# The kernel's tail: the last column group of the gated PLE output is summed, gated and stored in three parts

A Trainium2 kernel in raw Bass, reviewed for correctness before it was run.

## The reference

~~~python
import jax, jax.numpy as jnp
from jax import lax
import numpy as np
D_MODEL = 2048
BATCH = 1
SEQ = 256
DEPTH = 1
PLE_DIM = 256
EPS = 1e-6
CONV_CH = D_MODEL // 4
CONV_WIDTH = 31
GLA_HEADS = 4
GLA_DV = D_MODEL // 16
GLA_DK = GLA_DV // 2
GLA_GATE_RANK = 16
GLA_TAU = 16.0
GLA_CHUNK = 64
MOBA_HEADS = 8
MOBA_HD = D_MODEL // 16
MOBA_BLOCK = 256
MOBA_TOPK = 3
MOBA_Q_CHUNK = 64
N_BRANCH = 3
FFN_DIM = ((8 * D_MODEL // 3 + 255) // 256) * 256
FFN_CONV_WIDTH = 3
IN_SIZES = (2 * CONV_CH,
            GLA_HEADS * GLA_DK,
            GLA_HEADS * GLA_DK,
            GLA_HEADS * GLA_DV,
            GLA_HEADS * GLA_DV,
            GLA_GATE_RANK,
            MOBA_HEADS * MOBA_HD,
            MOBA_HEADS * MOBA_HD,
            MOBA_HEADS * MOBA_HD)
IN_COLS = sum(IN_SIZES)
kernel_name = "hybrid_conformer_gla_moba_block"
def rms_norm(x, g):
    xf = x.astype(jnp.float32)
    y = xf * lax.rsqrt(jnp.mean(xf * xf, axis=-1, keepdims=True) + EPS)
    return (y * g.astype(jnp.float32)).astype(x.dtype)
def layer_norm(x, g, b):
    xf = x.astype(jnp.float32)
    mu = jnp.mean(xf, axis=-1, keepdims=True)
    xc = xf - mu
    y = xc * lax.rsqrt(jnp.mean(xc * xc, axis=-1, keepdims=True) + EPS)
    return (y * g.astype(jnp.float32) + b.astype(jnp.float32)).astype(x.dtype)
def causal_dwconv(x, w):
    k_w = w.shape[0]
    s = x.shape[1]
    xp = jnp.pad(x, ((0, 0), (k_w - 1, 0), (0, 0)))
    out = xp[:, k_w - 1:k_w - 1 + s] * w[k_w - 1]
    for j in range(k_w - 1):
        out = out + xp[:, j:j + s] * w[j]
    return out
def conformer_conv_branch(z_glu, conv_w, conv_b, ln_g, ln_b, w_o):
    val, gate = jnp.split(z_glu, 2, axis=-1)
    a = val * jax.nn.sigmoid(gate)
    a = causal_dwconv(a, conv_w) + conv_b
    a = jax.nn.silu(layer_norm(a, ln_g, ln_b))
    return a @ w_o
def gla_branch(q, k, v, r, a_low, w_a2, b_a, norm_g, w_o):
    b_sz, s, _ = q.shape
    n_c = s // GLA_CHUNK
    q = q.reshape(b_sz, s, GLA_HEADS, GLA_DK) * (GLA_DK ** -0.5)
    k = k.reshape(b_sz, s, GLA_HEADS, GLA_DK)
    v = v.reshape(b_sz, s, GLA_HEADS, GLA_DV)
    log_a = jax.nn.log_sigmoid((a_low @ w_a2 + b_a).astype(jnp.float32)) / GLA_TAU
    log_a = log_a.reshape(b_sz, s, GLA_HEADS, GLA_DK)
    def to_chunks(t):
        return t.reshape(b_sz, n_c, GLA_CHUNK, GLA_HEADS, -1).transpose(1, 0, 3, 2, 4).astype(jnp.float32)
    tri = jnp.tril(jnp.ones((GLA_CHUNK, GLA_CHUNK), dtype=bool))
    def step(state, xs):
        qc, kc, vc, lac = xs
        bc = jnp.cumsum(lac, axis=2)
        inter = jnp.einsum('bhtd,bhde->bhte', qc * jnp.exp(bc), state)
        diff = bc[:, :, :, None, :] - bc[:, :, None, :, :]
        decay = jnp.exp(jnp.where(tri[None, None, :, :, None], diff, -jnp.inf))
        attn = jnp.einsum('bhtd,bhsd,bhtsd->bhts', qc, kc, decay)
        intra = jnp.einsum('bhts,bhse->bhte', attn, vc)
        b_last = bc[:, :, -1, :]
        k_dec = kc * jnp.exp(b_last[:, :, None, :] - bc)
        state = state * jnp.exp(b_last)[..., None] + jnp.einsum('bhsd,bhse->bhde', k_dec, vc)
        return state, inter + intra
    state0 = jnp.zeros((b_sz, GLA_HEADS, GLA_DK, GLA_DV), jnp.float32)
    _, o = lax.scan(step, state0, (to_chunks(q), to_chunks(k), to_chunks(v), to_chunks(log_a)))
    o = o.transpose(1, 0, 3, 2, 4).reshape(b_sz, s, GLA_HEADS, GLA_DV).astype(v.dtype)
    o = rms_norm(o, norm_g) * jax.nn.silu(r.reshape(b_sz, s, GLA_HEADS, GLA_DV))
    return o.reshape(b_sz, s, GLA_HEADS * GLA_DV) @ w_o
def moba_branch(q, k, v, q_norm_g, k_norm_g, w_o):
    b_sz, s, _ = q.shape
    q = rms_norm(q.reshape(b_sz, s, MOBA_HEADS, MOBA_HD), q_norm_g).transpose(0, 2, 1, 3)
    k = rms_norm(k.reshape(b_sz, s, MOBA_HEADS, MOBA_HD), k_norm_g).transpose(0, 2, 1, 3)
    v = v.reshape(b_sz, s, MOBA_HEADS, MOBA_HD).transpose(0, 2, 1, 3)
    s_pad = -(-s // MOBA_BLOCK) * MOBA_BLOCK
    pad = ((0, 0), (0, 0), (0, s_pad - s), (0, 0))
    q, k, v = jnp.pad(q, pad), jnp.pad(k, pad), jnp.pad(v, pad)
    n_blk = s_pad // MOBA_BLOCK
    top_k = min(MOBA_TOPK, n_blk)
    kb = k.reshape(b_sz, MOBA_HEADS, n_blk, MOBA_BLOCK, MOBA_HD)
    vb = v.reshape(b_sz, MOBA_HEADS, n_blk, MOBA_BLOCK, MOBA_HD)
    k_mean = jnp.mean(kb.astype(jnp.float32), axis=3)
    n_q = s_pad // MOBA_Q_CHUNK
    q_chunks = q.reshape(b_sz, MOBA_HEADS, n_q, MOBA_Q_CHUNK, MOBA_HD).transpose(2, 0, 1, 3, 4)
    b_idx = jnp.arange(b_sz)[:, None, None, None]
    h_idx = jnp.arange(MOBA_HEADS)[None, :, None, None]
    scale = MOBA_HD ** -0.5
    def chunk(args):
        c, qc = args
        q_pos = c * MOBA_Q_CHUNK + jnp.arange(MOBA_Q_CHUNK)
        q_blk = q_pos // MOBA_BLOCK
        blk_s = jnp.einsum('bhqd,bhnd->bhqn', qc.astype(jnp.float32), k_mean)
        past = jnp.arange(n_blk)[None, :] < q_blk[:, None]
        blk_s = jnp.where(past, blk_s, -jnp.inf)
        top_val, top_idx = lax.top_k(blk_s, top_k)
        sel_ok = jnp.isfinite(top_val)
        k_sel = kb[b_idx, h_idx, top_idx]
        v_sel = vb[b_idx, h_idx, top_idx]
        s_sel = jnp.einsum('bhqd,bhqjkd->bhqjk', qc, k_sel).astype(jnp.float32) * scale
        s_sel = jnp.where(sel_ok[..., None], s_sel, -jnp.inf)
        s_sel = s_sel.reshape(b_sz, MOBA_HEADS, MOBA_Q_CHUNK, top_k * MOBA_BLOCK)
        own_start = (c * MOBA_Q_CHUNK // MOBA_BLOCK) * MOBA_BLOCK
        k_own = lax.dynamic_slice_in_dim(k, own_start, MOBA_BLOCK, axis=2)
        v_own = lax.dynamic_slice_in_dim(v, own_start, MOBA_BLOCK, axis=2)
        s_own = jnp.einsum('bhqd,bhkd->bhqk', qc, k_own).astype(jnp.float32) * scale
        k_pos = own_start + jnp.arange(MOBA_BLOCK)
        s_own = jnp.where(k_pos[None, :] <= q_pos[:, None], s_own, -jnp.inf)
        probs = jax.nn.softmax(jnp.concatenate([s_sel, s_own], axis=-1), axis=-1).astype(v.dtype)
        p_sel = probs[..., :top_k * MOBA_BLOCK].reshape(b_sz, MOBA_HEADS, MOBA_Q_CHUNK, top_k, MOBA_BLOCK)
        p_own = probs[..., top_k * MOBA_BLOCK:]
        return (jnp.einsum('bhqjk,bhqjkd->bhqd', p_sel, v_sel)
                + jnp.einsum('bhqk,bhkd->bhqd', p_own, v_own))
    o = lax.map(chunk, (jnp.arange(n_q), q_chunks))
    o = o.transpose(1, 0, 3, 2, 4).reshape(b_sz, s_pad, MOBA_HEADS * MOBA_HD)[:, :s]
    return o @ w_o
def setup_inputs(seed: int = 0) -> dict:
    key = jax.random.key(seed)
    ks = jax.random.split(key, 32)
    L, D, F = DEPTH, D_MODEL, FFN_DIM
    def w(k, shape, fan_in):
        return jax.random.normal(k, shape, jnp.float32) * (fan_in ** -0.5)
    def gain(k, shape):
        return 1.0 + 0.05 * jax.random.normal(k, shape, jnp.float32)
    def bias(k, shape):
        return 0.01 * jax.random.normal(k, shape, jnp.float32)
    return {
        "x": jax.random.normal(ks[0], (BATCH, SEQ, D), jnp.float32),
        "p": jax.random.normal(ks[1], (DEPTH, BATCH, SEQ, PLE_DIM), jnp.float32),
        "norm_mix_g": gain(ks[2], (L, D)),
        "w_in": w(ks[3], (L, D, IN_COLS), D),
        "conv_w": w(ks[4], (L, CONV_WIDTH, CONV_CH), CONV_WIDTH),
        "conv_b": bias(ks[5], (L, CONV_CH)),
        "conv_ln_g": gain(ks[6], (L, CONV_CH)),
        "conv_ln_b": bias(ks[7], (L, CONV_CH)),
        "w_conv_out": w(ks[8], (L, CONV_CH, D), CONV_CH),
        "gla_w_a2": w(ks[9], (L, GLA_GATE_RANK, GLA_HEADS * GLA_DK), GLA_GATE_RANK),
        "gla_b_a": bias(ks[10], (L, GLA_HEADS * GLA_DK)),
        "gla_norm_g": gain(ks[11], (L, GLA_DV)),
        "w_gla_out": w(ks[12], (L, GLA_HEADS * GLA_DV, D), GLA_HEADS * GLA_DV),
        "moba_q_norm_g": gain(ks[13], (L, MOBA_HD)),
        "moba_k_norm_g": gain(ks[14], (L, MOBA_HD)),
        "w_moba_out": w(ks[15], (L, MOBA_HEADS * MOBA_HD, D), MOBA_HEADS * MOBA_HD),
        "w_gate": w(ks[16], (L, D, N_BRANCH * D), D),
        "b_gate": bias(ks[17], (L, N_BRANCH * D)),
        "w_out": w(ks[18], (L, D, D), D),
        "norm_ffn_g": gain(ks[19], (L, D)),
        "w_up": w(ks[20], (L, D, 2 * F), D),
        "ffn_conv_w": w(ks[21], (L, FFN_CONV_WIDTH, 2 * F), FFN_CONV_WIDTH),
        "w_down": w(ks[22], (L, F, D), F),
        "norm_ple_g": gain(ks[23], (L, D)),
        "w_ple_gate": w(ks[24], (L, D, D), D),
        "w_ple": w(ks[25], (L, PLE_DIM, D), PLE_DIM),
    }
def reference(x, p, norm_mix_g, w_in, conv_w, conv_b, conv_ln_g, conv_ln_b, w_conv_out,
              gla_w_a2, gla_b_a, gla_norm_g, w_gla_out, moba_q_norm_g, moba_k_norm_g, w_moba_out,
              w_gate, b_gate, w_out, norm_ffn_g, w_up, ffn_conv_w, w_down,
              norm_ple_g, w_ple_gate, w_ple):
    b_sz, s, d = x.shape
    offsets = np.cumsum(IN_SIZES)[:-1].tolist()
    for i in range(DEPTH):
        h = rms_norm(x, norm_mix_g[i])
        z = h @ w_in[i]
        z_glu, gq, gk, gv, gr, ga, mq, mk, mv = jnp.split(z, offsets, axis=-1)
        y_a = conformer_conv_branch(z_glu, conv_w[i], conv_b[i], conv_ln_g[i], conv_ln_b[i], w_conv_out[i])
        y_b = gla_branch(gq, gk, gv, gr, ga, gla_w_a2[i], gla_b_a[i], gla_norm_g[i], w_gla_out[i])
        y_c = moba_branch(mq, mk, mv, moba_q_norm_g[i], moba_k_norm_g[i], w_moba_out[i])
        gates = jax.nn.sigmoid(h @ w_gate[i] + b_gate[i]).reshape(b_sz, s, N_BRANCH, d)
        merged = gates[:, :, 0] * y_a + gates[:, :, 1] * y_b + gates[:, :, 2] * y_c
        x = x + merged @ w_out[i]
        h = rms_norm(x, norm_ffn_g[i])
        u = causal_dwconv(h @ w_up[i], ffn_conv_w[i])
        u_g, u_v = jnp.split(u, 2, axis=-1)
        x = x + (jax.nn.silu(u_g) * u_v) @ w_down[i]
        g = jax.nn.sigmoid(rms_norm(x, norm_ple_g[i]) @ w_ple_gate[i])
        x = x + g * (p[i] @ w_ple[i])
    return x
_drawn_inputs = setup_inputs
def setup_inputs(seed=0):
    import zlib
    import numpy as np
    out = dict(_drawn_inputs(seed))
    spreads = {}
    factors = {'conv_b': 8.0,
     'conv_ln_g': 3.001,
     'conv_ln_b': 27.555,
     'gla_b_a': 22.222,
     'gla_norm_g': 3.374,
     'moba_q_norm_g': 8.0,
     'moba_k_norm_g': 8.0,
     'b_gate': 8.0,
     'norm_ple_g': 26.56}
    for name, (base, spread) in spreads.items():
        noise = np.random.default_rng([zlib.crc32(name.encode()), seed]).standard_normal(out[name].shape)
        drawn = base * np.exp(spread * noise) if base else spread * noise
        out[name] = __import__('jax').numpy.asarray(drawn.astype(out[name].dtype))
    for name, factor in factors.items():
        out[name] = (out[name] * factor).astype(out[name].dtype)
    return out
~~~

## The kernel before

This version passed the check below.

Parts that the change does not touch are left out, as marked.

~~~python
import numpy as np
import concourse.bass as bass
from concourse import mybir
F32 = mybir.dt.float32
F32R = mybir.dt.float32r
ALU = mybir.AluOpType
ACT = mybir.ActivationFunctionType
AX_X = mybir.AxisListType.X
P = 128
D = 2048
S = 256
TT = S // P
KD = D // P
EPS = 1e-6
CONV_CH = D // 4
TAPS = 31
GLA_HEADS, GLA_DK, GLA_DV, GLA_RANK, GLA_TAU, GLA_CHUNK = 4, 64, 128, 16, 16.0, 64
HEADS, HD = 8, 128
PLE = 256
FFN = 5632
FT = FFN // P
FFN_TAPS = 3
RING = 4
W = 512
CH = 1024
QD = 4
C_VAL, C_GATE, C_QK, C_GV, C_GR, C_GA, C_MQ, C_MK, C_MV = 0, 512, 1024, 1536, 2048, 2560, 2576, 3600, 4624
GROUPS = []
def _plan():
    c = 0
    for name, count, chunks in (("val", 1, 8), ("gate", 1, 8), ("qk", 1, 8), ("alow", 1, 2),
                                ("gv", 1, 8), ("gr", 1, 8), ("mq", 1, 8), ("mk", 1, 8),
                                ("mq2", 1, 8), ("mk2", 1, 8), ("mv", 2, 8), ("yA", 4, 2),
                                ("gA", 4, 8), ("yB", 4, 2), ("gB", 4, 8), ("yC", 4, 4),
                                ("gC", 4, 8), ("wout", 4, 8), ("ple", 4, 1)):
        for g in range(count):
            GROUPS.append((name, g, c, chunks))
            c += chunks
    return c
UP1 = _plan()
PAIRS1, PAIRS2 = 6, 5
K1, K2 = PAIRS1 * QD, PAIRS2 * QD
DOWN1 = UP1 + 16 * PAIRS1
UP2 = DOWN1 + 4 * K1 // 2
DOWN2 = UP2 + 16 * PAIRS2
PLEG = DOWN2 + 4 * K2 // 2
END = PLEG + 32
GROUP_AT = {}
for _n, (_name, _g, _c0, _k) in enumerate(GROUPS):
    for _j in range(_k):
        GROUP_AT[_c0 + _j] = (_name, _g, _j, _k, _n)
FIRST = {(name, g): c0 for name, g, c0, _ in GROUPS}
LAST = {(name, g): c0 + k - 1 for name, g, c0, k in GROUPS}
NUMBER = {(name, g): n for n, (name, g, _, _) in enumerate(GROUPS)}
N_STRAIGHT = len(GROUPS)
PAR = 10
GLU = 19
DECAY = 28
SILU_R = LAST["gr", 0] + 5
CONV_LN = 57
GLA = 70
MOBA = FIRST["yB", 0]
U_H = 0
U_A = U_H + 8
U_B = U_A + 1
U_C = U_B + 1
U_P = U_C + HEADS
U_M = U_P + 1
U_X1 = U_M + 4
U_F = U_X1 + 4
U_X2 = U_F + PAIRS1 + PAIRS2
R_MIX, R_CB, R_LG, R_LB, R_GLA, R_Q, R_K, R_FFN, R_PLE, R_ALL = 0, 16, 20, 24, 28, 29, 30, 31, 47, 63
START = 8
STAT_CONV = 8
MASKED = -1e30
def trunk(nc, x, p, norm_mix_g, w_in, conv_w, conv_b, conv_ln_g, conv_ln_b, w_conv_out,
          gla_w_a2, gla_b_a, gla_norm_g, w_gla_out, moba_q_norm_g, moba_k_norm_g, w_moba_out,
          w_gate, b_gate, w_out, norm_ffn_g, w_up, ffn_conv_w, w_down,
          norm_ple_g, w_ple_gate, w_ple, out):
    KB = 1024
    base = (nc.sbuf_base + KB - 1) // KB * KB
    top = [base]
# ... lines 83 to 93 left out
    h_hi, h_lo = h_both[:, :, 0, :], h_both[:, :, 1, :]
    xtok = new("xtok", [P, TT, D])
    full = new("full", [P, 2, QD, S])
    ms = new("ms", [P, 10])
# ... lines 98 to 160 left out
    f_lo = ar("f_lo", [P, K1, S], 44.5, F32R)
    ple = ar("ple", [P, TT, D], 68.5)
    gt2 = ar("gt2", [P, TT, W], 8.5)
    fin = ar("fin", [P, 2, TT, W], 36.5)
    psum = nc.alloc_psum_tensor("psum", [P, 8, 512], F32)
    acc = [psum[:, b:b + 2, :].rearrange("p b (j s) -> p (b j) s", j=2) for b in (0, 6)]
    fa = psum[:, 2:4, :]
    fb = psum[:, 4:6, :]
    wide = [psum[:, QD * i:QD * i + QD, :] for i in range(2)]
    def flat(t):
        return t[:].rearrange("p a b -> p (a b)")
    def sem(name):
        return nc.alloc_semaphore(name)
# ... lines 174 to 179 left out
    gain_landed, par_landed, p_landed = sem("gain_landed"), sem("par_landed"), sem("p_landed")
    out_landed = [sem("out_landed0"), sem("out_landed1")]
    consts = sem("consts")
    ms_ready, rs_ready = sem("ms_ready"), sem("rs_ready")
# ... lines 184 to 187 left out
    rx_ready = sem("rx_ready")
    glu_ready, glu_turned, glu_taken = sem("glu_ready"), sem("glu_turned"), sem("glu_taken")
    gqk_turned, gqk_ready = sem("gqk_turned"), sem("gqk_ready")
    gr_ready, gr_turned, gr_taken = sem("gr_ready"), sem("gr_turned"), sem("gr_taken")
    rs_spread, rb_ready = sem("rs_spread"), sem("rb_ready")
    act_step, dve_step, pool_step = sem("act_step"), sem("dve_step"), sem("pool_step")
    la_sums, la_abs, la_exp, la_ready = sem("la_sums"), sem("la_abs"), sem("la_exp"), sem("la_ready")
    bc_sums, bc_ready = sem("bc_sums"), sem("bc_ready")
    conv_ready, mean_sums, xc_ready, xcsq_ready, var_sums, yh_ready, ytanh_ready = (
        sem(n) for n in ("conv_ready", "mean_sums", "xc_ready", "xcsq_ready", "var_sums", "yh_ready", "ytanh_ready"))
    xcsq_folded = sem("xcsq_folded")
    norm_sums, k_scaled, qk_turned, qk_taken = (sem(n) for n in ("norm_sums", "k_scaled", "qk_turned", "qk_taken"))
    exps_wanted, exps_ready, level_ready, level_sums, att_ready = (
        sem(n) for n in ("exps_wanted", "exps_ready", "level_ready", "level_sums", "att_ready"))
    gla_o, gla_osq, gla_oss, gla_r = sem("gla_o"), sem("gla_osq"), sem("gla_oss"), sem("gla_r")
    sc_sums, sc_ready, sc_exp, pr_ready, pr_turned, pT_ready, pv_sums = (
        sem(n) for n in ("sc_sums", "sc_ready", "sc_exp", "pr_ready", "pr_turned", "pT_ready", "pv_sums"))
    gate_ready, gate_merged = sem("gate_ready"), sem("gate_merged")
    bias_landed = [sem("bias_landed0"), sem("bias_landed1")]
    m_turned = sem("m_turned")
    p_turned = sem("p_turned")
    x_turned = sem("x_turned")
    tap_ready, cg_ready, tg_ready = sem("tap_ready"), sem("cg_ready"), sem("tg_ready")
    r2_ready, pg_ready, out_ready = sem("r2_ready"), sem("pg_ready"), sem("out_ready")
    tile0_sums, tile_gate = sem("tile0_sums"), sem("tile_gate")
    cv_ready = sem("cv_ready")
    rB_taken, low_sums, up_scaled = sem("rB_taken"), sem("low_sums"), sem("up_scaled")
    def filled(u):
        return u + 1 - U_A
    def unit_dst(u):
        if u == U_A:
            return a_hi[:], a_lo[:], 4
        if u == U_B:
            return o_hi[:], o_lo[:], 4
        if u < U_P:
            return c_hi[:, u - U_C:u - U_C + 1, :], c_lo[:, u - U_C:u - U_C + 1, :], 1
        if u == U_P:
            return p_hi[:], p_lo[:], 2
        if u < U_X1:
            k = 4 * (u - U_M)
            return m_hi[:, k:k + 4, :], m_lo[:, k:k + 4, :], 4
        raise AssertionError(u)
    def tokens(a):
        return a[:].rearrange("p (t j) s -> p t (j s)", t=TT)
    def turned(g):
        return (fa if g % 2 == 0 else fb)[:].rearrange("p b (j s) -> p (b j) s", j=2)
    def wait_taken(eng, n):
        eng.wait_ge(taken[n % 2], n // 2 + 1)
    NG_UP1 = N_STRAIGHT
# ... lines 237 to 239 left out
    NG_PLEG = NG_DOWN2 + 4
    assert NG_UP1 % 2 == 0
    rows = [(norm_mix_g[0], R_MIX), (conv_b[0], R_CB), (conv_ln_g[0], R_LG), (conv_ln_b[0], R_LB),
            (gla_norm_g[0], R_GLA), (moba_q_norm_g[0], R_Q), (moba_k_norm_g[0], R_K),
            (norm_ffn_g[0], R_FFN), (norm_ple_g[0], R_PLE)]
    par_dmas = len(rows) + 1 + FFN_TAPS + 2
    block = nc.Block()
    block.__enter__()
    @block.sync
    def _(sp):
        def chunk(c, src, k, i=None, step=0):
            if i is not None:
                sp.wait_ge(chunk_split, i * step + (c - RING + 1))
            elif c >= RING:
                sp.wait_ge(chunk_split, c - RING + 1)
            sp.dma_start(raw[:, c % RING, :].rearrange("p (k n) -> p k n", k=k),
                         src.rearrange("(k p) n -> p k n", p=P)).then_inc(chunk_landed[c % RING], 16)
        wi, wg = w_in[0], w_gate[0]
        cols = {"val": C_VAL, "gate": C_GATE, "qk": C_QK, "gv": C_GV, "gr": C_GR, "mq": C_MQ,
                "mk": C_MK, "mq2": C_MQ + W, "mk2": C_MK + W}
        for name, g, c0, n in GROUPS:
            if name == "gB" and g == 1:
                sp.wait_ge(chunk_used, FIRST["gB", 0])
                sp.dma_start(ptok[:], p[0, 0].rearrange("(t p) n -> p t n", p=P)).then_inc(p_landed, 16)
            if name in ("gA", "gB", "gC"):
                k = 4 * "ABC".index(name[1]) + g
                if k >= 2:
                    wait_taken(sp, NUMBER["g" + "ABC"[(k - 2) // 4], (k - 2) % 4])
                sp.dma_start(bias[:, k % 2, :], b_gate[0, k * W:(k + 1) * W].unsqueeze(0).broadcast_to([P, W])).then_inc(bias_landed[k % 2], 16)
            for j in range(n):
                c = c0 + j
                if c < 2:
                    k = slice(2 * c * P, 2 * c * P + 2 * P)
                    sp.dma_start(xtok[:, :, k], x[0, :, k].rearrange("(t p) n -> p t n", p=P)).then_inc((x_first, x_landed[0])[c], 16)
                elif c < START and c % 2 == 0:
                    q = c // 2
                    sp.dma_start(xtok[:, :, q * W:(q + 1) * W],
                                 x[0, :, q * W:(q + 1) * W].rearrange("(t p) n -> p t n", p=P)).then_inc(x_landed[q], 16)
                if name in cols:
                    chunk(c, wi[j * 256:(j + 1) * 256, cols[name]:cols[name] + W], 2)
                elif name == "alow":
                    chunk(c, wi[j * 1024:(j + 1) * 1024, C_GA:C_GA + P], 8)
                elif name == "mv":
                    chunk(c, wi[j * 256:(j + 1) * 256, C_MV + g * W:C_MV + (g + 1) * W], 2)
                elif name in ("gA", "gB", "gC"):
                    col = "ABC".index(name[1]) * D + g * W
                    chunk(c, wg[j * 256:(j + 1) * 256, col:col + W], 2)
                else:
                    w = {"yA": w_conv_out, "yB": w_gla_out, "yC": w_moba_out, "wout": w_out, "ple": w_ple}[name][0]
                    chunk(c, w[j * 256:(j + 1) * 256, g * W:(g + 1) * W], 2)
        def up(c0, pairs, pair0):
            with sp.Fori(0, pairs) as i:
                for part in range(2):
                    for j in range(8):
                        chunk(c0 + 8 * part + j,
                              w_up[0][j * 256:(j + 1) * 256, bass.ds(i * W + (part * FFN + pair0 * W), W)],
                              2, i, 16)
        def down(c0, kt, kt0):
            n = kt // 2
            with sp.Fori(0, 2) as i:
                for half in range(2):
                    for j in range(n):
                        chunk(c0 + half * n + j,
                              w_down[0][(kt0 + 2 * j) * P:(kt0 + 2 * j + 2) * P, bass.ds(i * 2 * W + half * W, W)],
                              2, i, 2 * n)
        up(UP1, PAIRS1, 0)
        down(DOWN1, K1, 0)
        up(UP2, PAIRS2, PAIRS1)
        down(DOWN2, K2, K1)
        with sp.Fori(0, 2) as i:
            for half in range(2):
                for j in range(8):
                    chunk(PLEG + 8 * half + j,
                          w_ple_gate[0][j * 256:(j + 1) * 256, bass.ds(i * 2 * W + half * W, W)], 2, i, 16)
        for g in range(4):
            for t in range(TT):
                if t == 0 or g == 3:
                    sp.wait_ge(out_ready, g + t + 1)
                sp.dma_start(out[0, t * P:(t + 1) * P, g * W:(g + 1) * W], fin[:, g % 2, t, :]).then_inc(out_landed[g % 2], 16)
        for s in range(2):
            sp.wait_ge(out_landed[s], 16 * 2 * TT)
    @block.gpsimd
    def _(pool):
        nc.gpsimd.memset(ones[:], 1.0).then_inc(pool_step, 1)
        nc.gpsimd.memset(small[:, 15:16], -0.5).then_inc(pool_step, 1)
        pool.wait_ge(pool_step, 2)
        nc.gpsimd.affine_select(out=ident[:], in_=ones[:], compare_op=ALU.is_equal, fill=0.0, base=0,
                                pattern=[[-1, P]], channel_multiplier=1).then_inc(consts, 1)
        def rsqrt(n, cols, at=0):
            pool.wait_ge(ms_ready, n)
            nc.gpsimd.tensor_tensor(ms[:, at:at + cols], ms[:, at:at + cols], small[:, 15:16].to_broadcast([P, cols]),
                                    ALU.pow).then_inc(rs_ready, 1)
        n = 2
        nc.gpsimd.memset(cmask[:], 0.0).then_inc(pool_step, 1)
        n += 1
        pool.wait_ge(pool_step, n)
        for b in (0, 2):
            nc.gpsimd.affine_select(out=cmask[:, b, :], in_=cmask[:, b, :], compare_op=ALU.is_ge, fill=MASKED,
                                    base=0, pattern=[[-1, P]], channel_multiplier=1).then_inc(pool_step, 1)
            n += 1
        for v, r in rows:
            pool.dma_start(pst[r:r + v.shape[0] // P, 0, :], v.rearrange("(r p) -> r p", p=P)).then_inc(par_landed, 16)
        pool.dma_start(pst[0:TAPS * QD, 1, :], conv_w[0].rearrange("w (j p) -> (w j) p", p=P)).then_inc(par_landed, 16)
        for k in range(FFN_TAPS):
            pool.dma_start(pst[0:2 * FT, 2 + k, :], ffn_conv_w[0, k].rearrange("(r p) -> r p", p=P)).then_inc(par_landed, 16)
# ... lines 345 to 360 left out
        for i in range(7):
# ... lines 362 to 369 left out
            nc.gpsimd.affine_select(out=v, in_=v, compare_op=ALU.is_ge, fill=0.0, base=half - 1,
                                    pattern=[[2 * half, P // (2 * half)], [0, half]],
                                    channel_multiplier=-1).then_inc(pool_step if i < 6 else consts, 1)
            n += 1
        rsqrt(1, TT)
        for k, (cols, first) in enumerate(((8, 0), (8, 0), (TT, STAT_CONV), (8, 0), (8, 0), (8, 0), (TT, 0), (TT, 0))):
            rsqrt(2 + k, cols, first)
    @block.tensor
    def _(pe):
        def products(dst, stat_hi, stat_lo, mov_hi, mov_lo, first, last):
            nc.tensor.matmul(dst, stat_hi, mov_hi, start=first, stop=False, skip_group_check=True)
            nc.tensor.matmul(dst, stat_hi, mov_lo, start=False, stop=False, skip_group_check=True)
            return nc.tensor.matmul(dst, stat_lo, mov_hi, start=False, stop=last, skip_group_check=True)
        def wide_chunk(c, part, kt, first, last, i, step):
            pe.wait_ge(chunk_split, i * step + (c + 1))
            tiles = [(k, j, slice(k * W + j * P, k * W + (j + 1) * P)) for k in range(2) for j in range(QD)]
            for k, j, w in tiles:
                nc.tensor.matmul(wide[part][:, j, :], w_hi[:, c % RING, w], h_both[:, kt + k, :, :].rearrange("p h s -> p (h s)"),
                                 start=first and k == 0, stop=False, skip_group_check=True)
            for k, j, w in tiles:
                mm = nc.tensor.matmul(wide[part][:, j, S:2 * S], w_lo[:, c % RING, w], h_hi[:, kt + k, :],
                                      start=False, stop=last and k == 1, skip_group_check=True)
            mm.then_inc(chunk_used, 1)
        def token_chunk(c, s, a_h, a_l, kt, first, last, i=None, step=0):
            pe.wait_ge(chunk_split, c + 1 if i is None else i * step + (c + 1))
            dst = flat(acc[s])
            for t in range(TT):
                for k in range(2):
                    o = dst[:, t * W:(t + 1) * W]
                    w = slice(k * W, (k + 1) * W)
                    sh, sl = a_h[:, kt + k, t * P:(t + 1) * P], a_l[:, kt + k, t * P:(t + 1) * P]
                    nc.tensor.matmul(o, sh, w_hi[:, c % RING, w], start=first and k == 0, stop=False, skip_group_check=True)
                    nc.tensor.matmul(o, sh, w_lo[:, c % RING, w], start=False, stop=False, skip_group_check=True)
                    mm = nc.tensor.matmul(o, sl, w_hi[:, c % RING, w], start=False, stop=last and k == 1, skip_group_check=True)
                if c == END - 1 and t < TT - 1:
                    mm.then_inc(tile0_sums, 1)
            mm.then_inc(chunk_used, 1)
        def column_sums(dst, src, n, k):
            for j in range(k):
                mm = nc.tensor.matmul(dst, ones[:], src[:, j, :n], start=j == 0, stop=j == k - 1, skip_group_check=True)
            return mm
        def turn_qk(k):
            if k:
                pe.wait_ge(qk_taken, k)
            else:
                pe.wait_ge(gr_taken, 1)
            if k % 2 == 0:
                wait_taken(pe, NUMBER[("mq", "mq2")[k // 2], 0])
            else:
                pe.wait_ge(k_scaled, k // 2 + 1)
            src = (gt, ktok)[k % 2]
            dst = turned(0)
            for j in range(QD):
                for t in range(TT):
                    mm = nc.tensor.transpose(dst[:, j, t * P:(t + 1) * P], src[:, t, j * P:(j + 1) * P], ident[:])
            mm.then_inc(qk_turned, 1)
        def token_sums(dst, src):
            for j in range(QD):
                for t in range(TT):
                    mm = nc.tensor.matmul(dst[:, 2 * j + t:2 * j + t + 1], src[:, j, t * P:(t + 1) * P], ones[:, 0:1],
# ... lines 430 to 436 left out
        def spread(n, dst, k, first=0):
            pe.wait_ge(rs_ready, n)
            for j in range(k):
                for t in range(TT):
                    i_ = 2 * j + t
                    mm = nc.tensor.matmul(dst[:, i_ * P:(i_ + 1) * P], ms[:, first + i_:first + i_ + 1].broadcast_to([P, P]), ident[:],
                                          start=True, stop=True, skip_group_check=True)
            mm.then_inc(rs_spread, 1)
# ... lines 445 to 447 left out
        pe.wait_ge(gain_landed, 16)
        nc.tensor.transpose(acc[0][:, 0, 0:KD], pst[0:KD, 5, :], ident[0:KD, 0:KD]).then_inc(gain_turned, 1)
        def turn_tokens(dst, src, at=0, blocks=range(QD)):
            for j in blocks:
# ... lines 452 to 454 left out
        def turn_input(q):
            pe.wait_ge(x_landed[q], 16)
            if q >= 2:
                pe.wait_ge(unit_split, U_H + 2 * (q - 2) + 2)
            turn_tokens(turned(q), xtok, q * W).then_inc(xq_turned, 1)
        def first_chunk():
            pe.wait_ge(unit_split, U_H + 1)
            for k in range(2):
                pe.wait_ge((first_split, chunk_split)[k], 1)
                for t in range(TT):
                    o = flat(acc[0])[:, t * W:(t + 1) * W]
                    w = slice(k * W, (k + 1) * W)
                    sh, sl = h_hi[:, k, t * P:(t + 1) * P], h_lo[:, k, t * P:(t + 1) * P]
                    nc.tensor.matmul(o, sh, w_hi[:, 0, w], start=k == 0, stop=False, skip_group_check=True)
                    nc.tensor.matmul(o, sh, w_lo[:, 0, w], start=False, stop=False, skip_group_check=True)
                    mm = nc.tensor.matmul(o, sl, w_hi[:, 0, w], start=False, stop=False, skip_group_check=True)
                if k == 0:
                    pe.wait_ge(x_landed[0], 16)
                    turn_tokens(turned(0), xtok, 0, (2, 3)).then_inc(xq_turned, 1)
            mm.then_inc(chunk_used, 1)
        pe.wait_ge(x_first, 16)
        turn_tokens(turned(0), xtok, 0, (0, 1)).then_inc(xq_turned, 1)
        levels = {GLA: 0}
        levels.update({GLA + 5 + 4 * n: n for n in range(1, 9)})
        def gla_level(n):
            if n == 0:
                pe.wait_ge(gqk_ready, 1)
                pe.wait_ge(yh_ready, 1)
                q, k = gqk[:, 0:2 * S], gqk[:, 2 * S:4 * S]
            else:
                pe.wait_ge(level_ready, n)
                q, k = lqk[:, 0:2 * S], lqk[:, 2 * S:4 * S]
            for hp in range(2):
                if n < 8:
                    for t in range(TT):
                        for half in range(2):
                            r = slice(64 * half, 64 * half + 64)
                            w = slice(hp * S + t * P, hp * S + (t + 1) * P)
                            m, tokens = 2 * hp + t, q[r, w]
                            if n:
                                tokens = tokens.rearrange("p (b two l) -> p b two l", two=2, l=1 << (n - 1))[:, :, 1, :]
                            cols = P // 2 if n else P
                            mm = nc.tensor.matmul(fb[:, half, m * cols:(m + 1) * cols], k[r, w], tokens,
                                                  start=True, stop=True, skip_group_check=True)
                else:
                    for half in range(2):
                        r = slice(64 * half, 64 * half + 64)
                        mm = nc.tensor.matmul(fb[:, half, hp * P:(hp + 1) * P], k[r, hp * S:hp * S + P],
                                              q[r, hp * S + P:hp * S + S], start=True, stop=True, skip_group_check=True)
# ... lines 504 to 521 left out
        def probs_v(h):
            pe.wait_ge(pT_ready, h + 1)
            if h == 0:
                for n in (0, 1):
                    wait_taken(pe, NUMBER["mv", n])
            else:
                pe.wait_ge(unit_full, filled(U_C + h - 1))
            nc.tensor.matmul(fb[:, 1, 0:S], mv[:, 0, h * HD:(h + 1) * HD], pT[:, h % 2, 0:S], start=True, stop=False, skip_group_check=True)
# ... lines 530 to 671 left out
        def pair(c0, group0, i, opening):
            for part in range(2):
                if opening and part == 1:
                    pe.wait_ge(rB_taken, 1)
                pe.wait_ge(taken[part], i + group0 // 2)
                for j in range(8):
                    if opening and part == 0 and j % 2 == 0:
# ... lines 679 to 718 left out
    def _(act):
        A = nc.scalar
# ... lines 721 to 734 left out
        def unit_to_high(u, src, dst, need=None):
            act.wait_ge(unit_full, filled(u) if need is None else need)
            A.copy(dst, src).then_inc(unit_high, 1)
        def unit(u):
            hi, _, n = unit_dst(u)
            unit_to_high(u, full[:, u % 2, 0:n, :], hi)
        act.wait_ge(consts, 1)
        A.activation(rB[:, 0:P], ones[:], ACT.Tanh).then_inc(act_step, 1)
        act.wait_ge(gain_ready, 1)
        for c in range(START):
            q = c // 2
            if c:
                high(c)
            act.wait_ge(xq_turned, q + 2 if c else 1)
            for k in (2 * c, 2 * c + 1):
                last = A.mul(h_hi[:, k, :], turned(q)[:, k % QD, :], par[:, R_MIX + k:R_MIX + k + 1])
# ... lines 751 to 788 left out
        for c in range(START, UP1 + 12):
# ... lines 790 to 793 left out
            if e in GROUP_AT and e == LAST[GROUP_AT[e][:2]] and not (GROUP_AT[e][0] == "ple" and e == c - RING):
# ... lines 795 to 802 left out
                elif name == "gate":
                    each_token(ACT.Tanh, tokens(tanhg), tokens(a), TT).then_inc(taken[number % 2], 1)
                elif name == "qk":
                    take_scaled(number, gqk[:].rearrange("p (t n) -> p t n", t=TT), 0).then_inc(taken[number % 2], 1)
# ... lines 807 to 831 left out
                elif name in ("gA", "gB", "gC"):
                    wait_taken(act, number)
                    A.activation(gt[:], gt[:], ACT.Tanh, scale=0.5).then_inc(gate_ready, 1)
                elif name == "ple":
                    take(number, ple[:, :, g * W:(g + 1) * W], flat(a).rearrange("p (t n) -> p t n", t=TT), 0.5)
# ... lines 837 to 869 left out
            if c == GLA:
                earlier()
                act.wait_ge(yh_ready, 1)
                A.activation(tanhg[:], val[:], ACT.Tanh).then_inc(ytanh_ready, 1)
            if c == GLA + 3:
                earlier()
# ... lines 876 to 888 left out
            i = c - MOBA
            if i % 4 == 2 and 6 <= i < 6 + 4 * HEADS:
                h = (i - 6) // 4
                earlier()
                act.wait_ge(sc_ready, h + 1)
                b = 2 + 6 * (h % 2)
                for t, w in ((0, slice(0, P)), (1, slice(P, 3 * P))):
                    last = A.activation(sc[:, h % 2, w], sc[:, h % 2, w], ACT.Exp, bias=small[:, b + t:b + t + 1],
                                        scale=rq[:, h // 4, 2 * (h % 4) + t:2 * (h % 4) + t + 1],
                                        accum_out=small[:, b + 2 + t:b + 3 + t])
                last.then_inc(sc_exp, 1)
            if i % 4 == 1 and 9 <= i < 9 + 4 * HEADS:
                h = (i - 9) // 4
                earlier()
# ... lines 903 to 905 left out
                A.copy(pT[:, h % 2, :], fb[:, 0, 0:3 * P]).then_inc(pT_ready, 1)
            if i % 4 == 0 and 12 <= i < 12 + 4 * HEADS:
                earlier()
                unit(U_C + (i - 12) // 4)
# ... lines 910 to 932 left out
        def up(c0, pairs, group0, pair0, u0):
            with act.Fori(0, pairs) as i:
# ... lines 935 to 941 left out
                earlier()
                A.activation(tg[:], cg[:], ACT.Tanh).then_inc(tg_ready, 1)
                for k in range(15, 20):
                    high(c0 + k, i, 16)
# ... lines 946 to 962 left out
        n = K2 // 2
        for c in range(DOWN2 + 12, END + 4):
            if c < END:
                high(c)
            if c >= PLEG + 12:
                earlier()
            for g in range(4):
                if c == DOWN2 + n * g + n + 3:
                    earlier()
                    x_squares(g, NG_DOWN2 + g)
                if c == DOWN2 + n * g + n + 4:
                    earlier()
                    x_high(g, 4 + g, R_PLE)
            for g in range(3):
                if c == PLEG + 8 * g + (13 if g == 0 else 11):
                    number = NG_PLEG + g
                    act.wait_ge(chunk_used, PLEG + 8 * g + 8)
                    act.wait_ge(r2_ready, 1)
                    if g:
                        act.wait_ge(pg_ready, g)
                    for t in range(TT):
                        last = A.activation(gt2[:, t, :], flat(acc[number % 2])[:, t * W:(t + 1) * W], ACT.Tanh,
                                            scale=small[:, 14 - t:15 - t])
                    last.then_inc(taken[number % 2], 1)
        act.wait_ge(pg_ready, 3)
        for t in range(TT):
            if t == 0:
                act.wait_ge(tile0_sums, 1)
            else:
                act.wait_ge(chunk_used, END)
            A.activation(gt2[:, t, :], flat(acc[(NG_PLEG + 3) % 2])[:, t * W:(t + 1) * W], ACT.Tanh,
                         scale=small[:, 14 - t:15 - t]).then_inc(tile_gate, 1)
    @block.vector
    def _(dve):
        V = nc.vector
        steps = [0]
        def step(ins):
            ins.then_inc(dve_step, 1)
            steps[0] += 1
        def sync():
            dve.wait_ge(dve_step, steps[0])
        splits = [0]
        def earlier():
            dve.wait_ge(chunk_split, splits[0])
        def split(c, i=None, step=0):
            splits[0] = c + 1 if i is None else i * step + (c + 1)
            dve.wait_ge(chunk_high, c + 1 if i is None else i * step + (c + 1))
            V.tensor_tensor(w_lo[:, c % RING, :], raw[:, c % RING, :], w_hi[:, c % RING, :].bitcast(F32),
                            ALU.subtract).then_inc(chunk_split, 1)
        def unit(u):
            hi, lo, n = unit_dst(u)
            dve.wait_ge(unit_high, u + 1)
            V.tensor_tensor(lo, full[:, u % 2, 0:n, :], hi.bitcast(F32), ALU.subtract).then_inc(unit_split, 1)
        def quad(a):
            return a.unsqueeze(1).broadcast_to([P, QD, S])
        def fold(dst, src):
            return V.tensor_reduce(dst, src.rearrange("p j s -> p s j"), AX_X, ALU.add)
        dve.wait_ge(gain_turned, 1)
        V.tensor_copy(par[:, 0:KD], acc[0][:, 0, 0:KD]).then_inc(gain_ready, 1)
        def first_half(w, high_done, split_done):
            dve.wait_ge(high_done, 1)
            V.tensor_tensor(w_lo[:, 0, w], raw[:, 0, w], w_hi[:, 0, w].bitcast(F32), ALU.subtract).then_inc(split_done, 1)
        for c in range(START):
# ... lines 1026 to 1032 left out
            if c == 0:
                first_half(slice(0, W), first_high, first_split)
                first_half(slice(W, 2 * W), chunk_high, chunk_split)
        def x_add(g, last_chunk, number):
            dve.wait_ge(chunk_used, last_chunk + 1)
            v = xtok[:, :, g * W:(g + 1) * W]
            V.tensor_tensor(v, v, tokens(acc[number % 2]), ALU.add).then_inc(taken[number % 2], 1)
        def x_low(g, u, gain):
            dve.wait_ge(unit_high, u + 1)
# ... lines 1042 to 1046 left out
        def gate_sum(k, last_chunk, number):
            dve.wait_ge(chunk_used, last_chunk + 1)
            dve.wait_ge(bias_landed[k % 2], 16 * (k // 2 + 1))
            for t in range(TT):
                last = V.scalar_tensor_tensor(gt[:, t, :], tokens(acc[number % 2])[:, t, :], rx[:, t:t + 1], bias[:, k % 2, :],
                                              ALU.mult, ALU.add)
            last.then_inc(taken[number % 2], 1)
        def m_low(g):
            dve.wait_ge(unit_high, U_M + g + 1)
            m = slice(QD * g, QD * g + QD)
            V.tensor_tensor(m_lo[:, m, :], turned(g), m_hi[:, m, :].bitcast(F32), ALU.subtract).then_inc(unit_split, 1)
        def x_mean(n):
# ... lines 1059 to 1067 left out
        def conv_tap(k):
            sync()
            for j in range(QD):
                src = apad[:, j, k:k + S]
                w = cw[:, k * QD + j:k * QD + j + 1]
                if k == 0:
                    last = V.tensor_scalar(val[:, j, :], src, w, par[:, R_CB + j:R_CB + j + 1], ALU.mult, ALU.add)
                else:
                    last = V.scalar_tensor_tensor(val[:, j, :], src, w, val[:, j, :], ALU.mult, ALU.add)
            if k < TAPS - 1:
                step(last)
            else:
                last.then_inc(conv_ready, 1)
        def level_exponents(n):
# ... lines 1082 to 1084 left out
            if n < 8:
# ... lines 1086 to 1089 left out
                if half < GLA_CHUNK:
                    last = V.tensor_tensor(e[:, :, 1, :], b[:, :, 1, :], end, ALU.subtract)
                else:
                    last = V.tensor_copy(e[:, :, 1, :], b[:, :, 1, :])
                last.then_inc(exps_wanted, 1)
# ... lines 1095 to 1401 left out
        with dve.Fori(0, 2) as i:
            for k in range(12, 12 + 2 * n):
                split(DOWN1 + k, i, 2 * n)
                for half in range(2):
                    if k == half * n + n + 3:
                        earlier()
                        dve.wait_ge(chunk_used, i * (2 * n) + (DOWN1 + half * n + n))
                        v = xtok[:, :, bass.ds(i * 2 * W + half * W, W)]
                        V.tensor_tensor(v, v, tokens(acc[half]), ALU.add).then_inc(taken[half], 1)
        d0 = up(UP2, PAIRS2, NG_UP2, PAIRS1, U_F + PAIRS1, d0)
        steps[0] = d0
        n = K2 // 2
        for c in range(DOWN2 + 12, END + 5):
            if c < END:
                split(c)
            if PLEG + 12 <= c:
# ... lines 1418 to 1421 left out
                    earlier()
                    x_add(g, last_chunk, NG_DOWN2 + g)
                if c == last_chunk + 5:
                    earlier()
                    x_low(g, U_X2 + g, R_PLE)
            if c == PLEG + 6:
                earlier()
                x_mean(9)
            if c == PLEG + 12:
                dve.wait_ge(rs_ready, 9)
                V.tensor_scalar(small[:, 14:15], ms[:, 0:1], 0.5, None, ALU.mult)
                V.tensor_scalar(small[:, 13:14], ms[:, 1:2], 0.5, None, ALU.mult).then_inc(r2_ready, 1)
            for g in range(3):
                if c == PLEG + 8 * g + (14 if g == 0 else 12):
                    number = NG_PLEG + g
                    cols = slice(g * W, (g + 1) * W)
                    wait_taken(dve, number)
                    if g >= 2:
                        dve.wait_ge(out_landed[g % 2], 16 * TT)
                    V.scalar_tensor_tensor(fin[:, g % 2, :, :], gt2[:], 1.0, ple[:, :, cols], ALU.add, ALU.mult).then_inc(pg_ready, 1)
                    dve.wait_ge(pg_ready, g + 1)
                    V.tensor_tensor(fin[:, g % 2, :, :], fin[:, g % 2, :, :], xtok[:, :, cols], ALU.add).then_inc(out_ready, 1)
        cols = slice(3 * W, 4 * W)
        dve.wait_ge(out_landed[1], 16 * TT)
        for t in range(TT):
            dve.wait_ge(tile_gate, t + 1)
            V.scalar_tensor_tensor(fin[:, 1, t, :], gt2[:, t, :], 1.0, ple[:, t, cols], ALU.add, ALU.mult).then_inc(pg_ready, 1)
            dve.wait_ge(pg_ready, 4 + t)
            V.tensor_tensor(fin[:, 1, t, :], fin[:, 1, t, :], xtok[:, t, cols], ALU.add).then_inc(out_ready, 1)
    block.__exit__(None, None, None)
_INS = ["x", "p", "norm_mix_g", "w_in", "conv_w", "conv_b", "conv_ln_g", "conv_ln_b", "w_conv_out",
        "gla_w_a2", "gla_b_a", "gla_norm_g", "w_gla_out", "moba_q_norm_g", "moba_k_norm_g", "w_moba_out",
        "w_gate", "b_gate", "w_out", "norm_ffn_g", "w_up", "ffn_conv_w", "w_down",
        "norm_ple_g", "w_ple_gate", "w_ple"]
def kernel(**inputs):
    import concourse.bacc as bacc
    from concourse.bass_utils import run_bass_kernel_spmd
    nc = bacc.Bacc("TRN2", target_bir_lowering=False, num_devices=1)
    arrays, args = {}, []
    for name in _INS:
        a = np.ascontiguousarray(inputs[name])
        arrays[f"in_{name}"] = a
        args.append(nc.dram_tensor(f"in_{name}", a.shape, mybir.dt.from_np(a.dtype), kind="ExternalInput").ap())
    out = nc.dram_tensor("out_0", (1, S, D), F32, kind="ExternalOutput").ap()
    trunk(nc, *args, out)
    r = run_bass_kernel_spmd(nc, [arrays], core_ids=[0])
    return r.results[0]["out_0"]
~~~

## The change

The change shortens the serial tail after the last weight chunk. The final token tile of the last 512-column group is cut into two 256-column halves, described by `LAST_PARTS`. The PE finishes the parts one after another and signals each, so ScalarE's tanh, VectorE's gate and residual add, and the output DMA of one part overlap the matmuls of the next. Only the last half tile is then left to drain after the last matmul.

~~~diff
--- before.py
+++ after.py
@@ -54,8 +54,9 @@
 NUMBER = {(name, g): n for n, (name, g, _, _) in enumerate(GROUPS)}
 N_STRAIGHT = len(GROUPS)
 PAR = 10
 GLU = 19
+LAST_PARTS = ((0, 0, W), (1, 0, W // 2), (1, W // 2, W // 2))
 DECAY = 28
 SILU_R = LAST["gr", 0] + 5
 CONV_LN = 57
 GLA = 70
@@ -208,9 +209,9 @@
     p_turned = sem("p_turned")
     x_turned = sem("x_turned")
     tap_ready, cg_ready, tg_ready = sem("tap_ready"), sem("cg_ready"), sem("tg_ready")
     r2_ready, pg_ready, out_ready = sem("r2_ready"), sem("pg_ready"), sem("out_ready")
-    tile0_sums, tile_gate = sem("tile0_sums"), sem("tile_gate")
+    part_sums, tile_gate = sem("part_sums"), sem("tile_gate")
     cv_ready = sem("cv_ready")
     rB_taken, low_sums, up_scaled = sem("rB_taken"), sem("low_sums"), sem("up_scaled")
     def filled(u):
         return u + 1 - U_A
@@ -310,15 +311,18 @@
             for half in range(2):
                 for j in range(8):
                     chunk(PLEG + 8 * half + j,
                           w_ple_gate[0][j * 256:(j + 1) * 256, bass.ds(i * 2 * W + half * W, W)], 2, i, 16)
-        for g in range(4):
+        for g in range(3):
             for t in range(TT):
-                if t == 0 or g == 3:
-                    sp.wait_ge(out_ready, g + t + 1)
+                if t == 0:
+                    sp.wait_ge(out_ready, g + 1)
                 sp.dma_start(out[0, t * P:(t + 1) * P, g * W:(g + 1) * W], fin[:, g % 2, t, :]).then_inc(out_landed[g % 2], 16)
-        for s in range(2):
-            sp.wait_ge(out_landed[s], 16 * 2 * TT)
+        for i, (t, c0, n) in enumerate(LAST_PARTS):
+            sp.wait_ge(out_ready, 4 + i)
+            sp.dma_start(out[0, t * P:(t + 1) * P, 3 * W + c0:3 * W + c0 + n], fin[:, 1, t, c0:c0 + n]).then_inc(out_landed[1], 16)
+        sp.wait_ge(out_landed[0], 16 * 2 * TT)
+        sp.wait_ge(out_landed[1], 16 * (TT + len(LAST_PARTS)))
     @block.gpsimd
     def _(pool):
         nc.gpsimd.memset(ones[:], 1.0).then_inc(pool_step, 1)
         nc.gpsimd.memset(small[:, 15:16], -0.5).then_inc(pool_step, 1)
@@ -392,18 +396,19 @@
             mm.then_inc(chunk_used, 1)
         def token_chunk(c, s, a_h, a_l, kt, first, last, i=None, step=0):
             pe.wait_ge(chunk_split, c + 1 if i is None else i * step + (c + 1))
             dst = flat(acc[s])
-            for t in range(TT):
+            parts = [(t, 0, W) for t in range(TT)] if c < END - 1 else LAST_PARTS
+            for i_, (t, c0, cols) in enumerate(parts):
                 for k in range(2):
-                    o = dst[:, t * W:(t + 1) * W]
-                    w = slice(k * W, (k + 1) * W)
+                    o = dst[:, t * W + c0:t * W + c0 + cols]
+                    w = slice(k * W + c0, k * W + c0 + cols)
                     sh, sl = a_h[:, kt + k, t * P:(t + 1) * P], a_l[:, kt + k, t * P:(t + 1) * P]
                     nc.tensor.matmul(o, sh, w_hi[:, c % RING, w], start=first and k == 0, stop=False, skip_group_check=True)
                     nc.tensor.matmul(o, sh, w_lo[:, c % RING, w], start=False, stop=False, skip_group_check=True)
                     mm = nc.tensor.matmul(o, sl, w_hi[:, c % RING, w], start=False, stop=last and k == 1, skip_group_check=True)
-                if c == END - 1 and t < TT - 1:
-                    mm.then_inc(tile0_sums, 1)
+                if c == END - 1 and i_ < len(parts) - 1:
+                    mm.then_inc(part_sums, 1)
             mm.then_inc(chunk_used, 1)
         def column_sums(dst, src, n, k):
             for j in range(k):
                 mm = nc.tensor.matmul(dst, ones[:], src[:, j, :n], start=j == 0, stop=j == k - 1, skip_group_check=True)
@@ -984,14 +989,14 @@
                         last = A.activation(gt2[:, t, :], flat(acc[number % 2])[:, t * W:(t + 1) * W], ACT.Tanh,
                                             scale=small[:, 14 - t:15 - t])
                     last.then_inc(taken[number % 2], 1)
         act.wait_ge(pg_ready, 3)
-        for t in range(TT):
-            if t == 0:
-                act.wait_ge(tile0_sums, 1)
+        for i, (t, c0, cols) in enumerate(LAST_PARTS):
+            if i < len(LAST_PARTS) - 1:
+                act.wait_ge(part_sums, i + 1)
             else:
                 act.wait_ge(chunk_used, END)
-            A.activation(gt2[:, t, :], flat(acc[(NG_PLEG + 3) % 2])[:, t * W:(t + 1) * W], ACT.Tanh,
+            A.activation(gt2[:, t, c0:c0 + cols], flat(acc[(NG_PLEG + 3) % 2])[:, t * W + c0:t * W + c0 + cols], ACT.Tanh,
                          scale=small[:, 14 - t:15 - t]).then_inc(tile_gate, 1)
     @block.vector
     def _(dve):
         V = nc.vector
@@ -1442,13 +1447,14 @@
                     dve.wait_ge(pg_ready, g + 1)
                     V.tensor_tensor(fin[:, g % 2, :, :], fin[:, g % 2, :, :], xtok[:, :, cols], ALU.add).then_inc(out_ready, 1)
         cols = slice(3 * W, 4 * W)
         dve.wait_ge(out_landed[1], 16 * TT)
-        for t in range(TT):
-            dve.wait_ge(tile_gate, t + 1)
-            V.scalar_tensor_tensor(fin[:, 1, t, :], gt2[:, t, :], 1.0, ple[:, t, cols], ALU.add, ALU.mult).then_inc(pg_ready, 1)
-            dve.wait_ge(pg_ready, 4 + t)
-            V.tensor_tensor(fin[:, 1, t, :], fin[:, 1, t, :], xtok[:, t, cols], ALU.add).then_inc(out_ready, 1)
+        for i, (t, c0, n) in enumerate(LAST_PARTS):
+            dve.wait_ge(tile_gate, i + 1)
+            part = slice(cols.start + c0, cols.start + c0 + n)
+            V.scalar_tensor_tensor(fin[:, 1, t, c0:c0 + n], gt2[:, t, c0:c0 + n], 1.0, ple[:, t, part], ALU.add, ALU.mult).then_inc(pg_ready, 1)
+            dve.wait_ge(pg_ready, 4 + i)
+            V.tensor_tensor(fin[:, 1, t, c0:c0 + n], fin[:, 1, t, c0:c0 + n], xtok[:, t, part], ALU.add).then_inc(out_ready, 1)
     block.__exit__(None, None, None)
 _INS = ["x", "p", "norm_mix_g", "w_in", "conv_w", "conv_b", "conv_ln_g", "conv_ln_b", "w_conv_out",
         "gla_w_a2", "gla_b_a", "gla_norm_g", "w_gla_out", "moba_q_norm_g", "moba_k_norm_g", "w_moba_out",
         "w_gate", "b_gate", "w_out", "norm_ffn_g", "w_up", "ffn_conv_w", "w_down",
~~~

## The check

The check is the build for the chip, then a run in the instruction-level simulator with its race detector on. The run must end, and the outputs must be finite and agree with the reference within bounds. The ways it can end:

A. it passes
B. a data race: two accesses to the same memory (SBUF, PSUM or DRAM) that nothing orders, a PSUM bank conflict among them
C. a semaphore race: a wait that different increments can meet, or an increment or clear that is not ordered with a wait and can change what the wait sees
D. deadlock or hang: instructions wait on each other for ever, whether the build finds the cycle, the simulator stops, or the run times out
E. NaN or inf turns up in an output or on the way
F. wrong values: finite, but they differ from the reference by more than the check allows
G. a read of memory that was never written or still holds another tile's data, or an access out of bounds
H. the build refuses the kernel: no space, an operand or instruction that the hardware rules do not allow, or a check of the builder such as low-precision accumulation
I. the chip stops the program with an error

## The review, before the run

**PSUM, last accumulator (least trusted).** `acc` is built from `psum[:, b:b + 2, :]` for b in (0, 6), and each bank holds 512 fp32.
- `NG_UP1` is asserted even. Adding 12, 4, 10 and 4 groups leaves `NG_PLEG` even, so `acc[(NG_PLEG + 3) % 2]` is `acc[1]`, banks 6 and 7.
- In `flat(acc[1])`, tile t = 0 is columns 0..511 (bank 6) and tile t = 1 is columns 512..1023 (bank 7).
- The old split was by tile, hence by bank: ScalarE read bank 6 while the PE wrote bank 7.
- The new entries `(1, 0, W // 2)` and `(1, W // 2, W // 2)` are columns 512..767 and 768..1023. Both lie in bank 7, on all 128 partitions.

The PE's order on the last chunk is part 0, `part_sums` = 1, part 1, `part_sums` = 2, then six 256-column matmuls for part 2, then `chunk_used`. ScalarE's trip i = 1 waits only on `act.wait_ge(part_sums, i + 1)`, which is 2. It then reads bank 7, columns 0..255.

Nothing makes the PE wait for that read before part 2, and the read does not wait for `chunk_used` at END. The six matmuls stream 1536 columns, at least 640 ns at 2.4 GHz. The ACTIVATE starts as soon as the semaphore arrives, so the two overlap in time.

The elements are disjoint, but the bank and all four quadrants are the same. The Trainium skill's PSUM page says such a pair must be ordered by bank × quadrant, and that disjoint columns still collide. The rest of the visible kernel keeps to that rule: `turn_tokens` is split into blocks (0, 1) and (2, 3), which are banks 2 and 3, and `probs_v` writes `fb[:, 1, ...]` while `pT` is copied from `fb[:, 0, ...]`.

**Accumulation.** On the last chunk `first` is false, so no matmul clears written bits. Each part adds both k slices and all three products. The weight slice `k * W + c0` matches output column `t * W + c0`. Values are unchanged, and `stop` is set per part.

**part_sums.** Two increments (i_ = 0, 1) against waits of 1 and 2, and the third part uses `chunk_used` at END. Only `c == END - 1` takes `LAST_PARTS`. The old `tile0_sums` depended on the same condition and worked, so that chunk is issued with its absolute number.

**tile_gate.** Three increments from ScalarE against waits of 1, 2 and 3. Safe.

**pg_ready.** It holds 3 after groups 0 to 2. Each part adds one, and VectorE waits for 4, 5 and 6 before reading `fin` back. Safe.

**out_ready.** 3, then 4, 5 and 6. SP waits for `g + 1` for the first groups and `4 + i` for the parts. Safe.

**out_landed.** Slot 0 gets four DMAs, 64 = `16 * 2 * TT`. Slot 1 gets two from group 1 and three parts, 80 = `16 * (TT + len(LAST_PARTS))`. VectorE waits for 32 on slot 1 before reusing `fin[:, 1]`, and no part DMA can be issued before that wait passes. Safe.

**SBUF reuse.** `gt2` is rewritten only after `pg_ready` reaches 3, when VectorE has finished reading group 2. Later parts of `gt2` and `fin` are disjoint column ranges, so ScalarE or VectorE writing the second half does not touch what VectorE or the DMA reads from the first.

**Shapes and names.** `part` adds c0 to 3·512, ending at 2048, within `ple`, `xtok` and `out`. The reused loop names (`i`, `n`, `c0`, `cols`) are not needed afterwards. A 256-column moving operand is already used by the wide and `probs_v` matmuls.

**Numerics and uninitialised reads.** The parts cover the tile exactly, 512 + 256 + 256 columns, so nothing is left unwritten.

The counts and values hold. The open place is the ScalarE read of bank 7 against the PE's remaining writes to bank 7.

Chances: A 0.14, B 0.78, C 0.02, D 0.01, E 0.01, F 0.01, G 0.01, H 0.01, I 0.01.

Forecast: B

## The result

The version failed with a data race.

~~~text
PsumBankConflict: PSUM bank conflict (core 0): Activation READ(psum) and the earlier PE WRITE(psum) both use PSUM bank 7, partitions 0-31, and nothing orders them: the earlier instruction is PE instruction #7696 and engine Activation is only synchronized with PE instructions through #7690. Two engines may not access one 2048-byte PSUM bank within the same 32-partition quadrant at the same time, reads included and whether or not their bytes overlap (here partitions 0-127 on PE and 0-127 on Activation): the bank is one single-ported RAM per partition and the hardware does not arbitrate. On trn2 the NEFF runs to completion and NRT reports TRAINIUM_NC_ERROR_TYPE_PSUM_COLLISION (NRT_EXEC_COMPLETED_WITH_ERR, code 1004), a colliding read can return corrupted data and a colliding Activation or DVE write is mostly dropped; measured for every pairing of a PE write, an Activation read or write and a DVE read or write in one block, clean across quadrants and across banks. Order the two with a semaphore wait, or put them on different banks. (neuron-cc's scheduler fences such pairs, in a pass concourse does not run; Tile serializes the accesses to each PSUM bank.)
Prior Instruction I-7709 :  PE Matmult out=[dt.float32@psum_set+3840:[[4096, 128], [1, 256]]] in=[dt.float32r@w_hi_50_set+1792:[[4096, 128], [1, 256]], dt.float32r@h_both_52_set+8064:[[8192, 128], [1, 128]]] start_tensor_calc=False stop_tensor_calc=True tile_size=(128, 128) tile_position=(0, 0)  update:S[chunk_used]++1
Current Instruction I-9681 : ACT Activation wait:S[part_sums]>=2 out=[dt.float32@gt2_117_set+512:[[1024, 128], [1, 256]]] in=[dt.float32@psum_set+3584:[[4096, 128], [1, 256]], 0, dt.float32@small_66_set+13:[[16, 128], [1, 1]], 0] func=ActivationFunctionType.Tanh  update:S[tile_gate]++1
~~~

## The repair

A later version passed the same check. Against the failing version:

~~~diff
--- before.py
+++ after.py
@@ -226,18 +226,23 @@
             return p_hi[:], p_lo[:], 2
         if u < U_X1:
             k = 4 * (u - U_M)
             return m_hi[:, k:k + 4, :], m_lo[:, k:k + 4, :], 4
         raise AssertionError(u)
     def tokens(a):
         return a[:].rearrange("p (t j) s -> p t (j s)", t=TT)
     def turned(g):
         return (fa if g % 2 == 0 else fb)[:].rearrange("p b (j s) -> p (b j) s", j=2)
+    def last_sums(i):
+        t, c0, n = LAST_PARTS[i]
+        if i == len(LAST_PARTS) - 1:
+            return fa[:, 0, 0:n]
+        return flat(acc[(NG_PLEG + 3) % 2])[:, t * W + c0:t * W + c0 + n]
     def wait_taken(eng, n):
         eng.wait_ge(taken[n % 2], n // 2 + 1)
     NG_UP1 = N_STRAIGHT
     NG_DOWN1 = NG_UP1 + 2 * PAIRS1
     NG_UP2 = NG_DOWN1 + 4
     NG_DOWN2 = NG_UP2 + 2 * PAIRS2
     NG_PLEG = NG_DOWN2 + 4
     assert NG_UP1 % 2 == 0
     rows = [(norm_mix_g[0], R_MIX), (conv_b[0], R_CB), (conv_ln_g[0], R_LG), (conv_ln_b[0], R_LB),
@@ -391,22 +396,22 @@
                 nc.tensor.matmul(wide[part][:, j, :], w_hi[:, c % RING, w], h_both[:, kt + k, :, :].rearrange("p h s -> p (h s)"),
                                  start=first and k == 0, stop=False, skip_group_check=True)
             for k, j, w in tiles:
                 mm = nc.tensor.matmul(wide[part][:, j, S:2 * S], w_lo[:, c % RING, w], h_hi[:, kt + k, :],
                                       start=False, stop=last and k == 1, skip_group_check=True)
             mm.then_inc(chunk_used, 1)
         def token_chunk(c, s, a_h, a_l, kt, first, last, i=None, step=0):
             pe.wait_ge(chunk_split, c + 1 if i is None else i * step + (c + 1))
             dst = flat(acc[s])
-            parts = [(t, 0, W) for t in range(TT)] if c < END - 1 else LAST_PARTS
+            parts = [(t, 0, W) for t in range(TT)] if c < END - 8 else LAST_PARTS
             for i_, (t, c0, cols) in enumerate(parts):
                 for k in range(2):
-                    o = dst[:, t * W + c0:t * W + c0 + cols]
+                    o = last_sums(i_) if c >= END - 8 else dst[:, t * W:(t + 1) * W]
                     w = slice(k * W + c0, k * W + c0 + cols)
                     sh, sl = a_h[:, kt + k, t * P:(t + 1) * P], a_l[:, kt + k, t * P:(t + 1) * P]
                     nc.tensor.matmul(o, sh, w_hi[:, c % RING, w], start=first and k == 0, stop=False, skip_group_check=True)
                     nc.tensor.matmul(o, sh, w_lo[:, c % RING, w], start=False, stop=False, skip_group_check=True)
                     mm = nc.tensor.matmul(o, sl, w_hi[:, c % RING, w], start=False, stop=last and k == 1, skip_group_check=True)
                 if c == END - 1 and i_ < len(parts) - 1:
                     mm.then_inc(part_sums, 1)
             mm.then_inc(chunk_used, 1)
         def column_sums(dst, src, n, k):
@@ -989,19 +994,19 @@
                         last = A.activation(gt2[:, t, :], flat(acc[number % 2])[:, t * W:(t + 1) * W], ACT.Tanh,
                                             scale=small[:, 14 - t:15 - t])
                     last.then_inc(taken[number % 2], 1)
         act.wait_ge(pg_ready, 3)
         for i, (t, c0, cols) in enumerate(LAST_PARTS):
             if i < len(LAST_PARTS) - 1:
                 act.wait_ge(part_sums, i + 1)
             else:
                 act.wait_ge(chunk_used, END)
-            A.activation(gt2[:, t, c0:c0 + cols], flat(acc[(NG_PLEG + 3) % 2])[:, t * W + c0:t * W + c0 + cols], ACT.Tanh,
+            A.activation(gt2[:, t, c0:c0 + cols], last_sums(i), ACT.Tanh,
                          scale=small[:, 14 - t:15 - t]).then_inc(tile_gate, 1)
     @block.vector
     def _(dve):
         V = nc.vector
         steps = [0]
         def step(ins):
             ins.then_inc(dve_step, 1)
             steps[0] += 1
         def sync():
~~~

## Which parts matter

Each of these was run through the same check:

- only the part of the repair at lines 235 to 235 (from `def wait_taken(eng, n):`) of the failing version: failed with a data race, as before
- the repair without its part at lines 400 to 403 (from `parts = [(t, 0, W) for t in range(TT)] if c < END - 1 else LAST_PARTS`) of the failing version: failed with a data race, as before
- the repair without its part at lines 998 to 998 (from `A.activation(gt2[:, t, c0:c0 + cols], flat(acc[(NG_PLEG + 3) % 2])[:, `) of the failing version: gave wrong values ("output 0 (1, 256, 2048): relative error 8.027e-02 (under 2e-2 is asked for); farthest at (0, 231, 1883): 1.9179298877716064 for 6.078608989715576")

## Why

**The fault.** `LAST_PARTS = ((0, 0, W), (1, 0, W // 2), (1, W // 2, W // 2))` cuts token tile 1 inside a PSUM bank. The last group sums into `acc[1]`, which is banks 6 and 7, so tile 1 is the whole of bank 7. Its two halves are elements 3584..3839 and 3840..4095 of `psum`. Those are the two offsets in the tool's message, `psum_set+3584` and `psum_set+3840`.

**The order of events.** On the last chunk the PE works through the parts in order.
1. It finishes part 0 in bank 6, and `part_sums` becomes 1.
2. It finishes part 1 in the first half of bank 7, and `part_sums` becomes 2.
3. It goes straight on to part 2 in the second half of bank 7. That is two k slices of three products, six matmuls, and the last carries `chunk_used`.

ScalarE's trip i = 1 waits with `act.wait_ge(part_sums, i + 1)`, which is 2, and then reads the first half of bank 7. The message identifies this trip: output `gt2_117_set+512` is t = 1, c0 = 0, and the scale `small_66_set+13` is `14 - t` for t = 1.

Activation is synchronised with the PE through #7690, and the conflicting write is #7696. The gap of six equals part 2's six matmuls. Nothing orders this pair: the read does not wait for `chunk_used` at END, and the PE waits for no `tile_gate`. The elements are disjoint, but the bank and all four quadrants are shared, and that is what the rule counts.

The earlier version split by tile. ScalarE read bank 6 while the PE wrote bank 7, and that version passed.

**The repair.** `last_sums(i)` gives the third part `fa[:, 0, 0:n]`, which is bank 2, and leaves parts 0 and 1 in banks 6 and 7. ScalarE then reads bank 7 while the PE writes bank 2. The two accesses no longer share a bank, so this is a cure and not a silencing of the check.

The partial runs separate the pieces.
- **The helper alone** changes nothing; the race remained.
- **Without the `token_chunk` lines** the race remained, because the PE still writes part 2 into bank 7. These lines remove the race.
- **Without the ScalarE line** no race was reported, but values were wrong. The third part's sums are in bank 2, while ScalarE still reads the second half of bank 7. The farthest error, token 231 and column 1883, lies in that part: tile 1, columns 1792..2047. By reading the code, what stands there is left from group 1, the previous user of `acc[1]`; no run printed the bank.

So the ScalarE line is the necessary partner of the move, but it does not remove the conflict itself.

The bound moves from `END - 1` to `END - 8` because a sum must stay in one place from its first matmul. Group 3 has eight chunks, so all eight must send the third part to bank 2. Its opening matmul with `start` then clears written bits in bank 2 only. Opening both halves with `start` inside bank 7 would have cleared part 1's bits.

**Not settled.** Lines late in the kernel that may use `fa` are left out, so the text does not show line by line that bank 2 is free by then; the passing run of the full repair supports it. A PE wait for `tile_gate` to reach 2 before part 2 would also order the pair, at the cost of the overlap (not run).

## On a chip

It can do harm on a chip: the Trainium skill's PSUM page reports that a PE write and a ScalarE read in one bank and quadrant raise `PSUM_COLLISION` (status 1004) even at disjoint columns, and that colliding reads mostly return wrong data. Here that could corrupt the tanh gate of the first half of tile 1 in the last group wherever the two overlap in time. This rests on that page and the tool's message; the kernel was not run on a chip.

## The review in hindsight

The review was right, and for the right reason. The deciding step was translating the new entries of `LAST_PARTS` into PSUM columns, 512..767 and 768..1023, and seeing that "Both lie in bank 7, on all 128 partitions." It then named the wait that is too weak, `act.wait_ge(part_sums, i + 1)` at i = 1, and the six following matmuls. The tool's message shows that same pair.

One statement is stronger than its support: "The ACTIVATE starts as soon as the semaphore arrives, so the two overlap in time." ScalarE must first finish the 512-column tanh of part 0, so the start may come later than the increment. The argument did not need a certain overlap. That nothing orders the two accesses was enough.

## What to carry to other kernels

When a producer-consumer handoff through PSUM is made finer, convert each new piece to a bank number, not only to an element range. A semaphore on the finished piece orders the reader after that piece, but not against the producer's next piece; if both lie in one bank and quadrant, the pair can collide although the bytes are disjoint. Moving a piece to another bank means moving its whole accumulation from the first matmul, and moving every reader with it, and the new bank must be checked to be free for that whole span: here, with the reader left behind, the race went away and the values were wrong.
